# Hymba layer: input projection, short convolutions, gated delta rule, output projection

A Trainium2 kernel in Tile, and a series of changes to it. Each change is traced through the code, then its result is given.

The kernel projects normalised hidden states with split F32R weights into `pj` PSUM tiles, and `post` hands each result to a convolution generator that stores it to DRAM scratch such as `scr`. In the `net` section, `dn_fronts` prepares the matrices of 24 pieces, `inverse` inverts the diagonal blocks of two pieces on GpSimd through `e_in` and `e_out`, and `dn_backs` carries each head's state through its pieces. The generators are interleaved while the program is built: `step` and `pump` use an estimated clock, so a `yield` decides only where instructions stand in program order. DVE keeps that order through `tc.manual_schedule`, other engines may run ready work early, and tile dependences and slots order the rest. A final section multiplies by `w_out`, adds the residual and normalises.

## The inputs

The reference program's inputs, by name, type and shape:

~~~text
x_prompt: float32 [1, 1024, 2048]
x_sample: float32 [1, 64, 2048]
state_conv_a: float32 [1, 1, 2, 1024]
state_conv_qkv: float32 [1, 1, 3, 3072]
state_delta: float32 [1, 1, 8, 128, 128]
meta_tokens: float32 [16, 2048]
norm_w: float32 [1, 2048]
w_in: float32 [1, 2048, 8208]
conv_a_w: float32 [1, 3, 1024]
conv_qkv_w: float32 [1, 4, 3072]
a_log: float32 [1, 8]
dt_bias: float32 [1, 8]
o_norm_w: float32 [1, 128]
w_out: float32 [1, 2048, 2048]
final_norm_w: float32 [2048]
~~~

## The kernel

This version passes the check below. Parts that the changes do not touch are left out, as marked.

~~~python
from collections import deque
from contextlib import ExitStack
import concourse.bass as bass
import concourse.tile as tile
from concourse import mybir
from concourse._compat import with_exitstack
F32 = mybir.dt.float32
F32R = mybir.dt.float32r
BF16 = mybir.dt.bfloat16
I32 = mybir.dt.int32
AF = mybir.ActivationFunctionType
ALU = mybir.AluOpType
PSUM = bass.MemoryType.PSUM
DRAM = bass.MemoryType.DRAM
P = 128
D = 2048
NK = D // P
NM = 16
NS = 64
NP_ = 1024
NH = 8
NCH = 9
NG = 3 * NH
EPS = 1e-6
BIG = 1e4
PIECES = ((0, 336), (336, 384), (720, 384))
PW = 384
KQ, QQ, VQ, ZQ = 0, 1, 2, 3
AB, AC, AX, AZ = 0, 1, 2, 3
# ... lines 30 to 33 left out
K_CW, K_CA, K_SQ, K_SA, K_NW, K_OW, K_AL, K_DT = 0, 96, 120, 192, 208, 224, 225, 233
NKP = 241
class Timed:
    def __init__(self, eng, clk, key, fixed, per):
        self._e, self._c, self._k, self._f, self._p = eng, clk, key, fixed, per
    def __getattr__(self, name):
        fn = getattr(self._e, name)
        def call(out, *a, **k):
            n = 1
            for d in out.shape[1:]:
                n *= d
            c = self._c
            c[self._k] = max(c[self._k], c["pe"]) + self._f + n * self._p
            return fn(out, *a, **k)
        return call
@with_exitstack
def hymba_kernel(ctx: ExitStack, tc: tile.TileContext, hT, x_prompt, x_sample, w_in, w_ba, w_out, cst1, cst2, par,
                 s_delta, fnw, y_p, y_s, o_ca, o_cq, o_dp, o_ds):
    nc = tc.nc
    clk = {"pe": 0.0, "dve": 0.0, "act": 0.0}
    V = Timed(nc.vector, clk, "dve", 0.09, 0.00104)
    S = Timed(nc.scalar, clk, "act", 0.2, 0.00083)
    G, T, Q = nc.gpsimd, nc.tensor, nc.sync
    def mm(out, lhsT, rhs, start, stop):
        n = 1
        for d in rhs.shape[1:]:
            n *= d
        if lhsT.dtype == F32R:
            clk["pe"] += max(n / 2400 + 0.003, 0.107)
        else:
            clk["pe"] += 4 * max(n, lhsT.shape[1]) / 2400
        T.matmul(out, lhsT, rhs, start=start, stop=stop)
    def tr(out, in_, idn):
        clk["pe"] += 0.105
        T.transpose(out, in_, idn)
    dram = ctx.enter_context(tc.tile_pool(name="dram", bufs=1, space=DRAM))
    scr = [[[dram.tile([P, PW], F32, tag=f"s{h}{w}{p}", name=f"scr{h}{w}{p}") for p in range(3)] for w in range(4)]
           for h in range(NH)]
    yscr = [[dram.tile([P, PW], F32, tag=f"y{t}{p}", name=f"yscr{t}{p}") for p in range(3)] for t in range(16)]
    gscr = dram.tile([NH * NCH, P], F32, tag="gscr", name="gscr")
    e_in, e_out = ([dram.tile([1, 61952], F32, tag=f"{n}{i}", name=f"{n}{i}") for i in range(4)]
                   for n in ("e_in", "e_out"))
    knd, atd, qsd = ([dram.tile([P, 3, P], F32, tag=f"{n}{i}", name=f"{n}{i}") for i in range(NG)]
                     for n in ("knd", "atd", "qsd"))
    btd = [dram.tile([64, 3, 64], F32, tag=f"btd{i}", name=f"btd{i}") for i in range(NG)]
    kmd = [dram.tile([P, P], F32, tag=f"kmd{i}", name=f"kmd{i}") for i in range(NH)]
    def strided(t, dims):
        return bass.AP(t.tensor, t.offset, dims)
    def whole(t):
        return strided(t, [[416, P], [4448, 3], [1, P]])
    def blocks(t):
        return strided(t, [[4448, 12], [416, 32], [1, 32]])
    cpool = ctx.enter_context(tc.tile_pool(name="cpool", bufs=1))
    big = ctx.enter_context(tc.tile_pool(name="big", bufs=4))
    wpool = ctx.enter_context(tc.tile_pool(name="wpool", bufs=2))
    pj = ctx.enter_context(tc.tile_pool(name="pj", bufs=4, space=PSUM))
    mix = ctx.enter_context(ExitStack())
    cv = mix.enter_context(tc.tile_pool(name="cv", bufs=2))
    def const(shape, name, dt=F32):
        return cpool.tile(shape, dt, tag=name, name=name)
    pk = const([P, NKP], "pk")
    Q.dma_start(pk, par)
    cst = const([P, NC1], "cst")
    ident = cst[:, C_ID:C_ID + P]
    cah = const([P, 24], "cah")
    owh = const([P, 1], "owh")
    st_q = const([P, 24, 2, 3], "st_q")
    st_a = const([P, 8, 2, 2], "st_a")
    rs0 = const([P, PIECES[0][1]], "rs0")
    gc = const([P, NH, NCH], "gc")
    hb = const([P, NH, NCH], "hb")
    nb = const([P, NH, NCH], "nb")
    nbeg = const([P, NH, NCH], "nbeg")
    kds = const([P, NH, NCH], "kds")
    kdm = const([P, NH], "kdm")
    egl = const([P, NH, NCH], "egl")
    egs = const([P, NH], "egs")
    def rsqrt(y, t, v):
        V.tensor_scalar(t.bitcast(I32), v.bitcast(I32), 1, None, ALU.logical_shift_right)
        V.tensor_scalar(y.bitcast(I32), t.bitcast(I32), -1, 0x5F3759DF, ALU.mult, ALU.add)
        for _ in range(3):
            V.tensor_tensor(t, y, y, ALU.mult)
            V.scalar_tensor_tensor(t, t, -0.5, v, ALU.mult, ALU.mult)
            V.scalar_tensor_tensor(y, t, 1.5, y, ALU.add, ALU.mult)
    def rsqrt_of(pool, v, n, tag):
        y = pool.tile([P, n], F32, tag=tag + "y", name=tag + "y")
        t = pool.tile([P, n], F32, tag=tag + "t", name=tag + "t")
        rsqrt(y, t, v)
        return y
    big0 = big.tile([P, NK, 672], F32R, tag="big0", name="x0", bufs=1)
    xh, xl = [big0[:, :, 0:336]], [big0[:, :, 336:672]]
    raws = [big.tile([P, NK, PW], F32, tag="big", name=f"raw{p}") for p in (0, 1)]
    def x_tiles(p):
        for o, name in ((xh, "xh"), (xl, "xl")):
            o.append(big.tile([P, NK, PW], F32R, tag="big", name=f"{name}{p}"))
# ... lines 129 to 134 left out
    def step(it):
        try:
            d = next(it[1])
        except StopIteration:
            return False
        it[0] = max(clk.values()) + (d or 0.0)
        return True
    def pump():
        moved = True
        while moved:
            moved = False
            for k in list(running):
                if running[k][0] <= clk["pe"]:
                    moved = True
                    if not step(running[k]):
                        del running[k]
        while convs and clk["dve"] - clk["pe"] < 0.7:
            if not step(convs[0]):
                convs.popleft()
    def flush_convs():
        while convs:
            if not step(convs[0]):
                convs.popleft()
    class Weights:
        def __init__(self, specs, shape, *places):
            self.specs, self.shape, self.places = specs, shape, places
            self.bufs = [sum(p[2][i] for p in places) for i in range(2)]
            self.ahead = self.bufs[1]
            self.i = self.n_load = self.n_split = 0
            self.raw, self.out = deque(), deque()
        def room(self, i, kind, dt=F32R):
            pool, tag, bufs = self.places[i % len(self.places)]
            return pool.tile(self.shape, dt, tag=tag + kind, name="w" + kind, bufs=bufs[kind != "r"])
        def load(self):
            wr = self.room(self.n_load, "r", F32)
            Q.dma_start(wr, self.specs[self.n_load])
            self.raw.append(wr)
            self.n_load += 1
        def split(self):
            while self.n_load < min(self.n_split + self.bufs[0], len(self.specs)):
                self.load()
            wr = self.raw.popleft()
            wh = self.room(self.n_split, "h")
            S.copy(wh, wr)
            wl = self.room(self.n_split, "l")
            V.tensor_tensor(wl, wr, wh.bitcast(F32), ALU.subtract)
            self.out.append((wh, wl))
            self.n_split += 1
        def get(self):
            while self.n_split < min(self.i + self.ahead, len(self.specs)):
                self.split()
            self.i += 1
            return self.out.popleft()
    halo = {}
    def keep(w, src, i=0):
        t = cv.tile([P, 3], F32, tag=f"halo{w}{i}", name="halo", bufs=1)
        halo[w, i] = t[:, :src.shape[1]]
        V.tensor_copy(halo[w, i], src)
    def cvt(name, tag="raw"):
        return cv.tile([P, 387 if tag == "raw" else PW], F32, tag=tag, name=name,
                       bufs={"raw": 3, "acc": 2, "ac": 3}[tag])
    def taps(out, raw, n, w, width):
        V.tensor_scalar(out[:, :n], raw[:, 0:n], w[:, 0:1], None, ALU.mult)
        V.scalar_tensor_tensor(out[:, :n], raw[:, 1:1 + n], w[:, 1:2], out[:, :n], ALU.mult, ALU.add)
        yield
        for j in range(2, width):
            V.scalar_tensor_tensor(out[:, :n], raw[:, j:j + n], w[:, j:j + 1], out[:, :n], ALU.mult, ALU.add)
    def z_tile(h, p, ps):
        t = cvt("th")
        if p == 0:
            zr = cvt("zr")
            V.tensor_tensor(zr[:, :320], ps[:, 16:336], rs0[:, 16:336], ALU.mult)
            S.activation(t[:, :320], zr[:, :320], AF.Tanh, scale=0.5)
            yield
            o = cvt("zo", "acc")
            V.scalar_tensor_tensor(o[:, 0:64], t[:, 0:64], 1.0, zr[:, 0:64], ALU.add, ALU.mult)
            V.scalar_tensor_tensor(o[:, P:PW], t[:, 64:320], 1.0, zr[:, 64:320], ALU.add, ALU.mult)
            V.memset(o[:, 64:P], 0.0)
        else:
            o = cvt("zo", "acc")
            S.activation(t[:, :PW], ps[:, :PW], AF.Tanh, scale=0.5)
            V.scalar_tensor_tensor(o, t[:, :PW], 1.0, ps[:, :PW], ALU.add, ALU.mult)
            yield
        Q.dma_start(scr[h][ZQ][p], o)
        done.add((ZQ, h, p))
    def b_tile(h, w, p, ps):
        t24 = {QQ: 0, KQ: 8, VQ: 16}[w] + h
        raw = cvt("raw")
        if p == 0:
            n = 339
            m0 = 12 if w == QQ else 0
            V.tensor_tensor(raw[:, 86:342], ps[:, 80:336], rs0[:, 80:336], ALU.mult)
            V.tensor_tensor(raw[:, 3:67], ps[:, 16:80], rs0[:, 16:80], ALU.mult)
            V.tensor_tensor(raw[:, 70 + m0:86], ps[:, m0:16], rs0[:, m0:16], ALU.mult)
            V.tensor_copy(raw[:, 0:3], pk[:, K_SQ + 3 * t24:K_SQ + 3 * t24 + 3])
            V.memset(raw[:, 67:70 + m0], 0.0)
            V.tensor_copy(st_q[:, t24, 0, :], raw[:, 64:67])
            keep(w, raw[:, 339:342], h % 2)
        else:
            n = PW
            S.copy(raw[:, 3:387], ps[:, :PW])
            V.tensor_copy(raw[:, 0:3], halo[w, h % 2])
            if p == 2:
                V.tensor_copy(st_q[:, t24, 1, :], raw[:, 384:387])
            else:
                keep(w, raw[:, 384:387], h % 2)
        yield
        acc = cvt("acc", "acc")
        yield from taps(acc, raw, n, pk[:, K_CW + 4 * t24:K_CW + 4 * t24 + 4], 4)
        S.activation(raw[:, :n], acc[:, :n], AF.Tanh, scale=0.5)
        yield
        if p == 0:
            o = cvt("co", "acc")
            for d, s, m in ((0, 0, 64), (64, 67, 16), (P, 83, 256)):
                V.scalar_tensor_tensor(o[:, d:d + m], raw[:, s:s + m], 1.0, acc[:, s:s + m], ALU.add, ALU.mult)
            V.memset(o[:, 80:P], 0.0)
        else:
            o = acc
            V.scalar_tensor_tensor(o, raw[:, :PW], 1.0, acc, ALU.add, ALU.mult)
        Q.dma_start(scr[h][w][p], o)
        done.add((w, h, p))
# ... lines 256 to 318 left out
    def post(kind, i, w, p, ps):
        if kind == "a":
            g = a_tile(i, w, p, ps)
        elif w == ZQ:
            g = z_tile(i, p, ps)
        else:
            g = b_tile(i, w, p, ps)
        it = [0.0, g]
        if step(it):
            convs.append(it)
    TILE0 = {("a", AB): 0, ("a", AC): 8, ("a", AX): 16, ("a", AZ): 24,
             ("b", QQ): 32, ("b", KQ): 40, ("b", VQ): 48, ("b", ZQ): 56}
    SKIP = {("a", AB): 16, ("a", AC): 14, ("a", AX): 14, ("a", AZ): 16,
            ("b", QQ): 12, ("b", KQ): 0, ("b", VQ): 0, ("b", ZQ): 16}
    ALLP = (0, 1, 2)
    AORD = (AC, AX, AZ, AB)
    jobs = [("a", j, w, (p,)) for p in ALLP for j in (0, 1) for w in AORD]
    NFIRST = len(jobs) // 3
# ... lines 337 to 341 left out
    YORD = [k for k in range(NK) if k not in (7, 15)] + [15, 7]
    stream = [None]
    def project(js, first=lambda k: None):
        ps = {}
        for j in js:
            for p in j[3]:
                ps[j[:3] + (p,)] = pj.tile([P, 512], F32, tag="pj", name=f"pj{p}")
# ... lines 349 to 362 left out
    def project_all(n):
        for _ in range(n):
            for key, ps in project([jobs.pop(0)]).items():
                post(*key, ps)
    with ExitStack() as pro:
        xs = pro.enter_context(tc.tile_pool(name="xs", bufs=1))
        pp = pro.enter_context(tc.tile_pool(name="pp", bufs=1, space=PSUM))
        one = xs.tile([P, P], F32, tag="one", name="one")
        V.memset(one, 1.0)
        W = stream[0] = Weights(chunks[:12 * NFIRST], [P, 4, P], (wpool, "w", (2, 2)), (xs, "p", (2, 2)))
        def x_load(o, p, k, n):
            a, m = PIECES[p]
            Q.dma_start(o[:, :, :m], hT[:, k:k + n, a:a + m])
        def x_pair(p, i):
            n = PIECES[p][1]
            if p < 2:
                return raws[p][:, 2 * i:2 * i + 2, :n]
            t = xs.tile([P, 2, PW], F32, tag="xr", name="xr", bufs=3)
            x_load(t, p, 2 * i, 2)
            return t
        def x_square(t, acc, i, eng):
            n = t.shape[2]
            d = acc if i == 0 else xs.tile([P, 2, PW], F32, tag="sq", name="sq", bufs=2)
            if eng is S:
                S.activation(d[:, :, :n], t, AF.Square)
            else:
                eng.tensor_tensor(d[:, :, :n], t, t, ALU.mult)
            if i:
                G.tensor_tensor(acc[:, :, :n], acc[:, :, :n], d[:, :, :n], ALU.add)
        def x_rstd(p, acc, out):
            n = PIECES[p][1]
            ps = pp.tile([P, 512], F32, tag="pp", name="ssx")
# ... lines 395 to 399 left out
            v = xs.tile([P, 3], F32, tag="v", name="v")
# ... lines 401 to 405 left out
            dg = xs.tile([P, 3, P], F32, tag="dg", name="dg")
            V.tensor_tensor(dg, ident[:, None, :].to_broadcast([P, 3, P]), r[:, :, None].to_broadcast([P, 3, P]),
                            ALU.mult)
            yield X_LAG[3]
            ps = pp.tile([P, 512], F32, tag="pp", name="rsx")
# ... lines 411 to 414 left out
        def x_split(p, i, t):
            for j in range(2):
                k, n = 2 * i + j, t.shape[2]
                w = pk[:, K_NW + k:K_NW + k + 1]
                S.activation(xh[p][:, k, :n], t[:, j], AF.Copy, scale=w)
                V.scalar_tensor_tensor(xl[p][:, k, :n], t[:, j], w, xh[p][:, k, :n].bitcast(F32), ALU.mult,
                                       ALU.subtract)
        def x_later(p):
            acc = xs.tile([P, 2, PW], F32, tag="acc", name="sqa")
            ahead = deque()
            for i in range(NK):
                while len(ahead) < (3 if p == 2 else 1) and i + len(ahead) < NK:
                    ahead.append(x_pair(p, (i + len(ahead)) % 8))
                t = ahead.popleft()
# ... lines 429 to 432 left out
                if i == 8:
                    yield X_LAG[1]
                    rsb = xs.tile([P, PW], F32, tag="rsb", name="rsb")
                    yield from x_rstd(p, acc, rsb)
                    yield X_LAG[4]
                    if p == 2:
                        x_tiles(2)
                G.tensor_tensor(t, t, rsb[:, None, :].to_broadcast([P, 2, PW]), ALU.mult)
                yield X_LAG[5]
                x_split(p, i - 8, t)
        X_LAG = (0.1, 2.6, 0.0, 3.4, 0.0, 1.8)
# ... lines 444 to 450 left out
        acc = xs.tile([P, 2, PW], F32, tag="acc", name="sqa")
        split = set()
        def first(kc):
            if kc in split:
                return
            split.add(kc)
            for i in (kc // 2, kc // 2 + 1):
                if i < 3:
                    x_square(x_pair(0, i), acc, i, G)
                x_split(0, i, x_pair(0, i))
# ... lines 461 to 471 left out
        def posts(kc):
            if kc == 4:
                for key, ps in held.items():
                    post(*key, ps)
# ... lines 476 to 478 left out
        for p in (1, 2):
            while running:
                clk["pe"] += 0.5
                pump()
# ... lines 483 to 486 left out
    with ExitStack() as pro:
        xs = pro.enter_context(tc.tile_pool(name="gate", bufs=1))
        pp = pro.enter_context(tc.tile_pool(name="pg", bufs=2, space=PSUM))
        wb = xs.tile([P, NK, 16], F32, tag="wb", name="wb")
        Q.dma_start(wb, w_ba)
        project_all(1)
        wbs = xs.tile([P, NK, 32], F32R, tag="wbs", name="wbs")
        S.copy(wbs[:, :, 0:16], wb)
        V.tensor_tensor(wbs[:, :, 16:32], wb, wbs[:, :, 0:16].bitcast(F32), ALU.subtract)
        lg = xs.tile([32, NCH * P], F32, tag="lg", name="lg")
        V.memset(lg[:, 80:P], 0.0)
        for p in range(3):
            a, n = PIECES[p]
            ps = pj.tile([P, 512], F32, tag="pj", name="pjb")
# ... lines 501 to 509 left out
        def gate():
            tl = xs.tile([P, NCH, 32], F32, tag="tl", name="tl")
            for c in range(NCH):
                tp = pp.tile([P, P], F32, tag="pp", name="tp")
# ... lines 514 to 516 left out
            def t72(name):
                return xs.tile([P, NH, NCH], F32, tag=name, name=name)
# ... lines 519 to 525 left out
            V.tensor_scalar(nb, th, -0.5, -0.5, ALU.mult, ALU.add)
            V.tensor_tensor(la, la, pk[:, K_DT:K_DT + 8, None].to_broadcast([P, NH, NCH]), ALU.add)
            ab = t72("ab")
            S.activation(ab, la, AF.Abs)
# ... lines 530 to 543 left out
            ea = xs.tile([P, 8], F32, tag="ea", name="ea")
            S.activation(ea, pk[:, K_AL:K_AL + 8], AF.Exp)
            V.tensor_scalar(ea, ea, -1.0, None, ALU.mult)
            g = t72("g")
            V.tensor_tensor(g, po, ea[:, :, None].to_broadcast([P, NH, NCH]), ALU.mult)
            c2 = xs.tile([P, NC2], F32, tag="c2", name="c2")
            Q.dma_start(c2, cst2)
            yield 2.8
            def summed(col, c0, c1):
                o = pp.tile([P, NH, NCH], F32, tag="pp", name="sm")
                mm(o[:, :, c0:c1], c2[:, col:col + P], g[:, :, c0:c1], True, True)
                return o[:, :, c0:c1]
            V.tensor_copy(gc[:, :, 0:1], summed(C_TRI0, 0, 1))
            V.tensor_copy(gc[:, :, 1:], summed(C_TRI, 1, NCH))
            gl, glm = t72("gl"), xs.tile([P, NH, 1], F32, tag="glm", name="glm")
            V.tensor_copy(gl[:, :, 0:1], summed(C_ONES, 0, 1))
            V.tensor_copy(glm, summed(C_ONEM, 0, 1))
            V.tensor_copy(gl[:, :, 1:], summed(C_ONE, 1, NCH))
            yield 0.3
            tp = pp.tile([P, P], F32, tag="pp", name="tp")
            tr(tp[:72, :], gc.rearrange("p h c -> p (h c)"), ident)
            gr = xs.tile([72, P], F32, tag="gr", name="gr")
            V.tensor_copy(gr, tp[:72, :])
            Q.dma_start(gscr, gr)
            yield 0.3
            S.activation(egl, gl, AF.Exp)
            V.tensor_copy(egs, egl[:, :, 0])
            eg = t72("eg")
            S.activation(eg, gc, AF.Exp)
            V.tensor_tensor(nbeg, eg, nb, ALU.mult)
            V.tensor_tensor(gl, gl, gc, ALU.subtract)
            V.tensor_scalar(gl, gl, 0.0, None, ALU.min)
            S.activation(kds, gl, AF.Exp)
            yield 0.3
            V.tensor_scalar(kds[:, :, 0], kds[:, :, 0], cst[:, C_RS:C_RS + 1], None, ALU.mult)
            V.tensor_tensor(glm, glm, gc[:, :, 0:1], ALU.subtract)
            V.tensor_scalar(glm, glm, 0.0, None, ALU.min)
            S.activation(kdm, glm[:, :, 0], AF.Exp)
            V.tensor_scalar(kdm, kdm, cst[:, C_RM:C_RM + 1], None, ALU.mult)
        running["gate"] = [0.0, gate()]
        project_all(1)
        while running:
            clk["pe"] += 0.5
            pump()
    done.add("gate")
    net = ExitStack()
    dn = net.enter_context(tc.tile_pool(name="dn", bufs=1))
    pd = net.enter_context(tc.tile_pool(name="pd", bufs=3, space=PSUM))
    po_ = net.enter_context(tc.tile_pool(name="po", bufs=1, space=PSUM))
    def tmp(name, tag, bufs, shape=(P, 3, P)):
        return dn.tile(list(shape), F32, tag=tag, name=name, bufs=bufs)
    def psd(name):
        return pd.tile([P, 4, P], F32, tag="pd", name=name)
    b32 = dn.tile([P, 3, P], F32, tag="b32", name="b32")
    b64 = dn.tile([P, 3, P], F32, tag="b64", name="b64")
    V.memset(b32, 0.0)
    V.memset(b64, 0.0)
    for e in e_out:
        Q.dma_start(whole(e), b32)
    def part(t, r, c, n):
        return bass.AP(t.tensor, t.offset + 416 * r + c, [[416, n], [4448, 3], [1, n]])
    def dn_front(h, p):
        f = 3 * h + p
        kq = tmp("kq", "kq", 1, (P, 3, 2, P))
        for i, w in ((0, KQ), (1, QQ)):
            Q.dma_start(kq[:, :, i, :], scr[h][w][p].rearrange("p (c t) -> p c t", t=P))
        gr = tmp("gr", "gr", 1)
        r0 = h * NCH + 3 * p
        Q.dma_start(gr, gscr[None, r0:r0 + 3, :].to_broadcast([P, 3, P]))
        yield 2.1
        c3 = slice(3 * p, 3 * p + 3)
        ss = dn.tile([P, 6], F32, tag="ss", name="ss", bufs=2)
        jk = dn.tile([P, P], BF16, tag="jk", name="jk")
        pq_ = psd("psq")
        for c in range(3):
            tr(pq_[:, c, :], kq[:, c, 1, :], ident)
        for c in range(3):
            S.activation(jk, pq_[:, c, :], AF.Square, accum_out=ss[:, 3 + c:4 + c])
        yield 0.0
        pk_ = psd("psk")
        for c in range(3):
            tr(pk_[:, c, :], kq[:, c, 0, :], ident)
        for c in range(3):
            S.activation(jk, pk_[:, c, :], AF.Square, accum_out=ss[:, c:c + 1])
        V.tensor_scalar(ss, ss, 4 * EPS, None, ALU.add)
        rq = rsqrt_of(dn, ss, 6, "rq")
        cq = scales[f] = dn.tile([P, 12], F32, tag="cq", name="cq", bufs=6)
        V.tensor_scalar(cq[:, 0:3], rq[:, 3:6], float(P) ** -0.5, None, ALU.mult)
        V.tensor_tensor(cq[:, 3:6], hb[:, h, c3], rq[:, 0:3], ALU.mult)
        V.tensor_tensor(rq[:, 3:6], rq[:, 0:3], rq[:, 0:3], ALU.mult)
        V.tensor_tensor(cq[:, 6:9], nbeg[:, h, c3], rq[:, 3:6], ALU.mult)
        V.tensor_tensor(cq[:, 9:12], nb[:, h, c3], rq[:, 3:6], ALU.mult)
        kn = tmp("kn", "kn", 1)
        V.tensor_tensor(kn, pk_[:, 0:3, :], kds[:, h, c3, None].to_broadcast([P, 3, P]), ALU.mult)
        Q.dma_start(knd[f], kn)
        if p == 0:
            km = dn.tile([P, P], F32, tag="km", name="km")
            V.tensor_scalar(km, pk_[:, 0, :], kdm[:, h:h + 1], None, ALU.mult)
            Q.dma_start(kmd[h], km)
        yield 0.0
        bm = tmp("bm", "bm", 1)
        for c in range(3):
            cc = 3 * p + c
            V.scalar_tensor_tensor(bm[:, c, :], gr[:, c, :], gc[:, h, cc:cc + 1], cst[:, C_MS:C_MS + P], ALU.subtract,
                                   ALU.max)
        S.activation(bm, bm, AF.Exp, scale=-1.0)
        at = tmp("at", "at", 1)
        for c in range(3):
            cc = 3 * p + c
            V.scalar_tensor_tensor(at[:, c, :], gr[:, c, :], gc[:, h, cc:cc + 1], cst[:, C_MT:C_MT + P], ALU.subtract,
                                   ALU.min)
        S.activation(at, at, AF.Exp)
        S.activation(gr, gr, AF.Exp)
        if p == 0:
            V.memset(bm[64:P, 0, 0:64], 0.0)
            V.memset(at[0:64, 0, 64:P], 0.0)
        yield 0.0
        bt = tmp("bt", "bt", 1, (64, 3, 64))
        for c in range(3):
            pm = psd("psm")
            mm(pm[:, 0:2, :], kq[:, c, 0, :], kq[:, c, :, :], True, True)
            V.scalar_tensor_tensor(bm[:, c, :], pm[:, 0, :], cq[:, 9 + c:10 + c], bm[:, c, :], ALU.mult, ALU.mult)
            V.tensor_tensor(bt[:, c, :], pm[0:64, 0, 64:P], at[0:64, c, 64:P], ALU.mult)
            V.tensor_tensor(at[:, c, :], pm[:, 1, :], at[:, c, :], ALU.mult)
            yield 0.0
        V.tensor_tensor(kq[:, :, 1, :], kq[:, :, 1, :], gr, ALU.mult)
        yield 0.2
        Q.dma_start(whole(e_in[f % 4]), bm)
        Q.dma_start(btd[f], bt)
        Q.dma_start(atd[f], at)
        Q.dma_start(qsd[f], kq[:, :, 1, :])
    def inverse(g):
        eT = dn.tile([24, 32, 32], F32, tag="eT", name="eT")
        sl = [(2 * g + i) % 4 for i in range(2)]
        for i, e in enumerate(sl):
            G.dma_start(eT[12 * i:12 * i + 12], blocks(e_in[e]))
        G.memset(eT.rearrange("m a b -> m (a b)")[:, 0:1024:33], 1.0)
        tm = dn.tile([24, 240], F32, tag="tm", name="tm")
        for j in range(1, 31):
            n = 31 - j
            t = tm[:, 0:n * j].rearrange("m (i r) -> m i r", r=j)
            G.tensor_tensor(t, eT[:, j + 1:32, j:j + 1].to_broadcast([24, n, j]),
                            eT[:, j:j + 1, 0:j].to_broadcast([24, n, j]), ALU.mult)
            G.tensor_tensor(eT[:, j + 1:32, 0:j], eT[:, j + 1:32, 0:j], t, ALU.add)
        for i, e in enumerate(sl):
            G.dma_start(blocks(e_out[e]), eT[12 * i:12 * i + 12])
        pool_free[0] = inv_done[g] = max(clk["pe"] + EL[0], pool_free[0]) + EL[1]
    EL = (5.0, 40.0)
    def dn_fronts():
        for f in range(NG):
            h, p = divmod(f, 3)
            while f % 2 == 0 and f - backs[0] >= 4:
                yield 1.0
            while not {(KQ, h, p), (QQ, h, p)} <= done:
                yield 1.0
            yield from dn_front(h, p)
            if f % 2:
                inverse(f // 2)
    def dn_backs():
        for f in range(NG):
            h, p = divmod(f, 3)
            while f // 2 not in inv_done or not {(VQ, h, p), (ZQ, h, p)} <= done:
                yield 1.0
            if inv_done[f // 2] > clk["pe"]:
                yield inv_done[f // 2] - max(clk.values())
            yield from dn_back(h, p)
            backs[0] += 1
    def dn_back(h, p):
        f = 3 * h + p
        cq = scales.pop(f)
        tn = tmp("tn", "tn", 1)
        Q.dma_start(tn, whole(e_out[f % 4]))
        for r in (32, 96):
            Q.dma_start(b32[r:r + 32, :, r - 32:r], part(e_in[f % 4], r, r - 32, 32))
        vT = tmp("vT", "tb", 2)
        Q.dma_start(vT.rearrange("p c t -> p (c t)"), scr[h][VQ][p])
        kq = tmp("kq", "kqb", 1, (P, 3, 2, P))
        Q.dma_start(kq[:, :, 0, :], scr[h][KQ][p].rearrange("p (c t) -> p c t", t=P))
        Q.dma_start(b64[0:64, :, 64:P], btd[f])
        kn = tmp("kn", "knb", 1)
        Q.dma_start(kn, knd[f])
        if p == 0:
            km = dn.tile([P, P], F32, tag="kmb", name="km")
            Q.dma_start(km, kmd[h])
            s = dn.tile([P, P], F32, tag="s", name="s0", bufs=2)
            Q.dma_start(s, s_delta[h])
            state[h] = s
        at = tmp("at", "atb", 1)
        Q.dma_start(at, atd[f])
        Q.dma_start(kq[:, :, 1, :], qsd[f])
        yield 2.5
        ti = tmp("ti", "ti", 1)
        V.transpose(ti.rearrange("p c t -> p (c t)"), tn.rearrange("p c t -> p (c t)"))
        yield 0.3
        px = psd("psx")
        for c in range(3):
            mm(px[:, c, :], b32[:, c, :], ti[:, c, :], True, True)
        x = tmp("x", "tb", 2)
        S.copy(x, px[:, 0:3, :])
        yield 0.3
        py = psd("psy")
        for c in range(3):
            mm(py[:, c, :], tn[:, c, :], x[:, c, :], True, True)
        V.tensor_tensor(ti, ti, py[:, 0:3, :], ALU.add)
        pv = psd("psv")
        for c in range(3):
            tr(pv[:, c, :], vT[:, c, :], ident)
        vb = tmp("vb", "vb", 1)
        V.tensor_tensor(vb, pv[:, 0:3, :], cq[:, 3:6, None].to_broadcast([P, 3, P]), ALU.mult)
        zg = tmp("zg", "tb", 2)
        Q.dma_start(zg.rearrange("p c t -> p (c t)"), scr[h][ZQ][p])
        yield 0.3
        po = po_.tile([P, 4, P], F32, tag="po", name="po")
        for c in range(3):
            cc = 3 * p + c
            s = state[h]
            pr = psd("psr")
            r = dn.tile([P, P], F32, tag="u", name="r", bufs=2)
            if cc == 0:
                mm(pr[0:64, 0, :], kq[:, c, 0, 0:64], s, True, True)
                V.tensor_copy(r[64:128], vb[64:128, 0, :])
                V.scalar_tensor_tensor(r[0:64], pr[0:64, 0, :], cq[0:64, 6:7], vb[0:64, 0, :], ALU.mult, ALU.add)
            else:
                mm(pr[:, 0, :], kq[:, c, 0, :], s, True, True)
                V.scalar_tensor_tensor(r, pr[:, 0, :], cq[:, 6 + c:7 + c], vb[:, c, :], ALU.mult, ALU.add)
# ... lines 769 to 771 left out
            u = dn.tile([P, P], F32, tag="u1", name="u1", bufs=1)
# ... lines 773 to 781 left out
            u = dn.tile([P, P], F32, tag="u", name="u", bufs=2)
            S.copy(u, pu[:, 0, :])
            yield 1.05
            pn = psd("psn")
            mm(pn[:, 0, :], kn[:, c, :], u, True, True)
            if cc == 0:
                mm(pn[:, 1, :], km, u, True, True)
            sn = dn.tile([P, P], F32, tag="s", name="sn", bufs=2)
            if cc == 0:
                so = dn.tile([P, P], F32, tag="u", name="so", bufs=2)
# ... lines 792 to 802 left out
        ss = dn.tile([P, 3], F32, tag="so2", name="so2", bufs=2)
        jk = dn.tile([P, P], BF16, tag="jk", name="jk")
# ... lines 805 to 808 left out
        V.tensor_scalar(ss, ss, EPS, None, ALU.add)
        ro = rsqrt_of(dn, ss, 3, "ro")
        V.tensor_tensor(ro, ro, cq[:, 0:3], ALU.mult)
        on = tmp("on", "tb", 2)
        V.tensor_tensor(on, po[:, 0:3, :], ro[:, :, None].to_broadcast([P, 3, P]), ALU.mult)
        yield 3.2
        pot = psd("pot")
# ... lines 816 to 823 left out
        done.add(("y", 8 + h, p))
    backs = [0]
    running["front"] = [0.0, dn_fronts()]
    running["back"] = [0.0, dn_backs()]
# ... lines 828 to 832 left out
    def y_tiles(p):
        if p == 1:
            y0, yh = None, big.tile([P, NK, PW], F32R, tag="big", name="yh1")
        else:
            y0 = big.tile([P, NK, 672], F32R, tag="big0", name=f"yh{p}", bufs=1)
            yh, yl = y0[:, :, 0:PW], y0[:, :, 256:640]
        if p:
            yl = big.tile([P, NK, PW], F32R, tag="big", name=f"yl{p}")
        ys[p] = (yh, yl, y0)
    def y_loads(p, order, room, depth):
        m = 320 if p == 0 else PW
        ahead = deque()
        for i, k in enumerate(order):
            while len(ahead) < depth and i + len(ahead) < NK:
                j = order[i + len(ahead)]
                while ("y", j, p) not in done:
                    yield 1.0
                yr = room()
# ... lines 851 to 867 left out
    def h_tile(p):
        hres[p] = big.tile([P, 3, D], F32, tag="big", name=f"hres{p}")
    def h_load(p, t, n):
        ns = slice(n * 512, (n + 1) * 512)
        r, src, _ = rows[p][t]
        Q.dma_start(hres[p][:r, t, ns], src[:, ns])
    def products(o, p, t, k, wh, wl, first, last):
        yh, yl = ys[p][:2]
        ts = slice(t * P, (t + 1) * P)
        mm(o, yh[:, k, ts], wh, first, False)
        if p or t:
            mm(o, yl[:, k, ts], wh, False, False)
        mm(o, yh[:, k, ts], wl, False, last)
    def block(p, n, weights, order):
        pool = pj if n % 2 else pj2
        ps = [pool.tile([P, 512], F32, tag="pj", name=f"po{t}") for t in range(3)]
        for i, k in enumerate(order):
            wh, wl = weights(i)
            for t in range(3):
                products(ps[t], p, t, k, wh, wl, i == 0, i == NK - 1)
            if i in (4, 7, 10):
                h_load(p, i // 3 - 1, n)
            pump()
        return ps
    project_all(len(jobs) - 1)
    while running:
        clk["pe"] += 0.5
        pump()
    net.close()
    ob = ctx.enter_context(tc.tile_pool(name="ob", bufs=1, side="right"))
    pj2 = ctx.enter_context(tc.tile_pool(name="pj2", bufs=4, space=PSUM))
    W = Weights([w_out[n, k] for p in range(3) for n in range(4) for k in (range(NK) if p or n else YORD)
                 if p < 2 or n < 3], [P, 512], (ob, "wo", (5, 4)))
    yroom = lambda: ob.tile([P, PW], F32, tag="yr", name="yr", bufs=3)
# ... lines 902 to 908 left out
    def late(i):
        return W.get()
    def first_weights(i):
        while ready[0] < min(i + 2, NK):
            step(y0)
        return W.get()
# ... lines 915 to 919 left out
    of = ctx.enter_context(tc.tile_pool(name="of", bufs=1))
    fw = of.tile([P, D], F32, tag="fw", name="fw")
    def evac(p, t, n, ps, ssq):
        ns = slice(n * 512, (n + 1) * 512)
        r, hr = rows[p][t][0], hres[p]
        if r == NS:
            sl = of.tile([NS, 512], F32, tag="sl", name="sl")
            S.copy(sl, ps[NS:P, :])
            V.tensor_tensor(hr[:NS, t, ns], ps[:NS, :], hr[:NS, t, ns], ALU.add)
            V.tensor_tensor(hr[:NS, t, ns], hr[:NS, t, ns], sl, ALU.add)
        else:
            V.tensor_tensor(hr[:, t, ns], ps, hr[:, t, ns], ALU.add)
        jk = of.tile([P, 512], BF16, tag="jk", name="jk")
        S.activation(jk[:r], hr[:r, t, ns], AF.Square, accum_out=ssq[:r, t, n:n + 1])
    def finish(p, t, ssq, spread=0):
        r, _, dst = rows[p][t]
        hr = hres[p]
        sv = of.tile([P, 1], F32, tag="sv", name="sv", bufs=2)
        if r < P:
            V.memset(sv, 1.0)
        V.tensor_reduce(sv[:r], ssq[:r, t, :], mybir.AxisListType.X, ALU.add)
        V.tensor_scalar(sv, sv, 1.0 / D, EPS, ALU.mult, ALU.add)
        ri = rsqrt_of(of, sv, 1, "rf")
# ... lines 943 to 953 left out
    FIN = 0.6
    last = []
    def after(p, ssq):
# ... lines 957 to 961 left out
        else:
            y0 = ys[2][2]
            wa = big.tile([P, 12, 512], F32R, tag="big", name="wa")
            wb = big.tile([P, 12, 512], F32R, tag="big", name="wb")
            for k in range(NK):
                wr = ob.tile([P, 512], F32, tag="wq", name="wq", bufs=2)
# ... lines 968 to 978 left out
    for p in range(3):
        ssq = of.tile([P, 3, 4], F32, tag="ssq", name="ssq", bufs=2)
        if p == 0:
            y_tiles(1)
            h_tile(1)
            running["y1"] = [0.0, y_loads(1, range(NK), yroom, 3)]
            Q.dma_start(fw, fnw[None, :].to_broadcast([P, D]))
        elif p == 2:
            h_tile(2)
        for n in range(4):
            if p == 2 and n == 3:
                while running:
                    clk["pe"] += 0.5
                    pump()
                for t in range(3):
                    h_load(p, t, n)
                for t in range(3):
                    ps = pj.tile([P, 512], F32, tag="pj", name=f"po{t}")
# ... lines 997 to 1009 left out
        if p < 2:
            while running:
                clk["pe"] += 0.5
                pump()
# ... lines 1014 to 1034 left out
def kernel(**inputs):
# ... lines 1036 to 1039 left out
    def cols(v, n):
        v = v.reshape(-1, n, P)
        return np.ascontiguousarray(v.transpose(2, 1, 0)).reshape(P, -1)
# ... lines 1043 to 1059 left out
    for name, v in ins.items():
        v = np.ascontiguousarray(v)
        arrays[f"in_{name}"] = v
        args.append(nc.dram_tensor(f"in_{name}", v.shape, mybir.dt.from_np(v.dtype), kind="ExternalInput").ap())
    for name, shape in outs:
        args.append(nc.dram_tensor(f"out_{name}", shape, F32, kind="ExternalOutput").ap())
    with tile.TileContext(nc) as tc:
        with tc.manual_schedule(engines={mybir.EngineType.DVE}):
            hymba_kernel(tc, *args)
    r = run_bass_kernel_spmd(nc, [arrays], core_ids=[0]).results[0]
# ... lines 1070 to 1076 left out
~~~

## The check

Each version is built for the chip and then run in the instruction-level simulator with its race detector on. The run must end, and the outputs must be finite and agree with the reference within bounds. A version can fail by a data race (a PSUM bank conflict among them), a semaphore race, a deadlock, NaN or inf, wrong values, a read of memory that it has not written, or a refusal by the build. The simulator fills memory that was never written with NaN and refuses most reads of bytes that still belong to an earlier tile. Tile gives a tile its slot at its first write; tiles of one tag take their slots in the order in which the code first writes them, while other ready work may be reordered; a deadlock over slots is found when the kernel is built.

## Change 1, to the kernel above

~~~diff
--- before.py
+++ after.py
@@ -71,7 +71,7 @@
            for h in range(NH)]
     yscr = [[dram.tile([P, PW], F32, tag=f"y{t}{p}", name=f"yscr{t}{p}") for p in range(3)] for t in range(16)]
     gscr = dram.tile([NH * NCH, P], F32, tag="gscr", name="gscr")
-    e_in, e_out = ([dram.tile([1, 61952], F32, tag=f"{n}{i}", name=f"{n}{i}") for i in range(4)]
+    e_in, e_out = ([dram.tile([1, 61952], F32, tag=f"{n}{i}", name=f"{n}{i}") for i in range(6)]
                    for n in ("e_in", "e_out"))
     knd, atd, qsd = ([dram.tile([P, 3, P], F32, tag=f"{n}{i}", name=f"{n}{i}") for i in range(NG)]
                      for n in ("knd", "atd", "qsd"))
@@ -214,9 +214,10 @@
             o = cvt("zo", "acc")
             S.activation(t[:, :PW], ps[:, :PW], AF.Tanh, scale=0.5)
             V.scalar_tensor_tensor(o, t[:, :PW], 1.0, ps[:, :PW], ALU.add, ALU.mult)
-            yield
         Q.dma_start(scr[h][ZQ][p], o)
         done.add((ZQ, h, p))
+        if p:
+            yield
     def b_tile(h, w, p, ps):
         t24 = {QQ: 0, KQ: 8, VQ: 16}[w] + h
         raw = cvt("raw")
@@ -587,6 +588,7 @@
             pump()
     done.add("gate")
     net = ExitStack()
+    net.enter_context(tc.manual_schedule(engines={mybir.EngineType.SP}))
     dn = net.enter_context(tc.tile_pool(name="dn", bufs=1))
     pd = net.enter_context(tc.tile_pool(name="pd", bufs=3, space=PSUM))
     po_ = net.enter_context(tc.tile_pool(name="po", bufs=1, space=PSUM))
@@ -610,7 +612,7 @@
         gr = tmp("gr", "gr", 1)
         r0 = h * NCH + 3 * p
         Q.dma_start(gr, gscr[None, r0:r0 + 3, :].to_broadcast([P, 3, P]))
-        yield 2.1
+        yield 4.0
         c3 = slice(3 * p, 3 * p + 3)
         ss = dn.tile([P, 6], F32, tag="ss", name="ss", bufs=2)
         jk = dn.tile([P, P], BF16, tag="jk", name="jk")
@@ -668,13 +670,13 @@
             yield 0.0
         V.tensor_tensor(kq[:, :, 1, :], kq[:, :, 1, :], gr, ALU.mult)
         yield 0.2
-        Q.dma_start(whole(e_in[f % 4]), bm)
+        Q.dma_start(whole(e_in[f % 6]), bm)
         Q.dma_start(btd[f], bt)
         Q.dma_start(atd[f], at)
         Q.dma_start(qsd[f], kq[:, :, 1, :])
     def inverse(g):
         eT = dn.tile([24, 32, 32], F32, tag="eT", name="eT")
-        sl = [(2 * g + i) % 4 for i in range(2)]
+        sl = [(2 * g + i) % 6 for i in range(2)]
         for i, e in enumerate(sl):
             G.dma_start(eT[12 * i:12 * i + 12], blocks(e_in[e]))
         G.memset(eT.rearrange("m a b -> m (a b)")[:, 0:1024:33], 1.0)
@@ -692,7 +694,7 @@
     def dn_fronts():
         for f in range(NG):
             h, p = divmod(f, 3)
-            while f % 2 == 0 and f - backs[0] >= 4:
+            while f % 2 == 0 and f - backs[0] > 4:
                 yield 1.0
             while not {(KQ, h, p), (QQ, h, p)} <= done:
                 yield 1.0
@@ -712,9 +714,9 @@
         f = 3 * h + p
         cq = scales.pop(f)
         tn = tmp("tn", "tn", 1)
-        Q.dma_start(tn, whole(e_out[f % 4]))
+        Q.dma_start(tn, whole(e_out[f % 6]))
         for r in (32, 96):
-            Q.dma_start(b32[r:r + 32, :, r - 32:r], part(e_in[f % 4], r, r - 32, 32))
+            Q.dma_start(b32[r:r + 32, :, r - 32:r], part(e_in[f % 6], r, r - 32, 32))
         vT = tmp("vT", "tb", 2)
         Q.dma_start(vT.rearrange("p c t -> p (c t)"), scr[h][VQ][p])
         kq = tmp("kq", "kqb", 1, (P, 3, 2, P))
@@ -731,7 +733,7 @@
         at = tmp("at", "atb", 1)
         Q.dma_start(at, atd[f])
         Q.dma_start(kq[:, :, 1, :], qsd[f])
-        yield 2.5
+        yield 4.0
         ti = tmp("ti", "ti", 1)
         V.transpose(ti.rearrange("p c t -> p (c t)"), tn.rearrange("p c t -> p (c t)"))
         yield 0.3
~~~

The change enlarges `e_in` and `e_out` to six entries with a matching index and gate, puts the SP queue in program order for the `net` section, lengthens two yields and moves the `z_tile` yield after its store. Two things are to be checked: whether no SP transfer waits on work that needs a later SP transfer, and whether an entry's last reader precedes its reuse under `f - backs[0] > 4`.

For `p` above 0, `z_tile` now writes `o`, issues `Q.dma_start(scr[h][ZQ][p], o)` and only then yields, so a posted piece gives back its `acc` slot through a store already on SP. `convs` runs one generator at a time, and a `b_tile` takes `acc` only after its first yield. Of the two slots, one may stay with that `b_tile` while posted pieces pass through the other. In the `net` section, `load` runs at most `bufs[0]` raw tiles ahead of `split`, so the split that frees a raw slot is coded first. `dn_fronts` and `dn_backs` wait on `done` and `inv_done`, which are set after the stores and `inverse` are issued. The slots that their loads take were last used by code already issued. Each of these waits points backwards.

For even `f`, the gate leaves `backs[0]` at least `f - 4`, so backs through `f - 5` are fully issued. Front `f` reuses the entry of `f - 6`, and front `f + 1` that of `f - 5`; the loads of `tn` and `b32` from both stand earlier. Pieces `f - 4` to `f + 1` are live: six entries, and six `cq` slots.

Verdict: it passes the check.

Result: the version passed the check.

## Change 2, on top of change 1

~~~diff
--- before.py
+++ after.py
@@ -214,10 +214,9 @@
             o = cvt("zo", "acc")
             S.activation(t[:, :PW], ps[:, :PW], AF.Tanh, scale=0.5)
             V.scalar_tensor_tensor(o, t[:, :PW], 1.0, ps[:, :PW], ALU.add, ALU.mult)
+            yield
         Q.dma_start(scr[h][ZQ][p], o)
         done.add((ZQ, h, p))
-        if p:
-            yield
     def b_tile(h, w, p, ps):
         t24 = {QQ: 0, KQ: 8, VQ: 16}[w] + h
         raw = cvt("raw")
@@ -612,7 +611,7 @@
         gr = tmp("gr", "gr", 1)
         r0 = h * NCH + 3 * p
         Q.dma_start(gr, gscr[None, r0:r0 + 3, :].to_broadcast([P, 3, P]))
-        yield 4.0
+        yield 2.1
         c3 = slice(3 * p, 3 * p + 3)
         ss = dn.tile([P, 6], F32, tag="ss", name="ss", bufs=2)
         jk = dn.tile([P, P], BF16, tag="jk", name="jk")
@@ -733,7 +732,7 @@
         at = tmp("at", "atb", 1)
         Q.dma_start(at, atd[f])
         Q.dma_start(kq[:, :, 1, :], qsd[f])
-        yield 4.0
+        yield 2.5
         ti = tmp("ti", "ti", 1)
         V.transpose(ti.rearrange("p c t -> p (c t)"), tn.rearrange("p c t -> p (c t)"))
         yield 0.3
~~~

The change moves the `z_tile` yield for later pieces back before the store of `o`, and shortens the yields after the loads in `dn_front` and `dn_back`, keeping SP in program order. Two things are to be checked: whether no SP transfer ahead of that store depends on the `acc` slot it releases, and whether the loads in `dn_front` and `dn_back` can complete in their new SP positions.

`cvt` gives tag `acc` two slots. In `z_tile`, pieces 1 and 2 write `o` in the step that `post` takes and now yield before `Q.dma_start(scr[h][ZQ][p], o)`. Piece 0 yields earlier, after its `Tanh`, with no `o` yet. When `project_all` has posted pieces 0, 1 and 2 of a `ZQ` job in a row, both slots are held, and `convs` is stepped from its front: piece 0 writes `o` and issues its store, then piece 1 issues its store, then piece 2.

SP keeps that order inside `net`. Store 0 needs piece 0's `scalar_tensor_tensor` into `o`. That instruction needs a third `acc` slot. A slot is free only after store 1 or store 2, and both stand behind store 0 on SP. No member of this circle can move.

The loads in `dn_front` and most of those in `dn_back` use single-slot tags such as `kq`, `gr` and `tn`, whose earlier users belong to the preceding run of the same generator; the shorter yields leave that unchanged. The stuck write also holds up DVE, so later projections stop and the `big` slots stay taken.

Verdict: it deadlocks.

Result: the version deadlocked.

~~~text
DeadlockException: Deadlock detected!
Tile hres0_19868 (needed by I-19992, InstDMACopy from kernel.py::874) is waiting for a slot of tag 'big' of pool 'big' (bufs=4); all of that tag's slots are held by xh1_354, xh2_1520, xl1_355, xl2_1521.
Tile zo_3967 (needed by I-3968, InstTensorScalarPtr from kernel.py::47) is waiting for a slot of tag 'acc' of pool 'cv' (bufs=2); all of that tag's slots are held by zo_3927, zo_3931.
If the tiles on a line above must be live at the same time, raise bufs= for their tag or give some of them another tag.
  line 1067, in kernel: with tile.TileContext(nc) as tc:
~~~

## Change 3, to the kernel above

~~~diff
--- before.py
+++ after.py
@@ -71,7 +71,7 @@
            for h in range(NH)]
     yscr = [[dram.tile([P, PW], F32, tag=f"y{t}{p}", name=f"yscr{t}{p}") for p in range(3)] for t in range(16)]
     gscr = dram.tile([NH * NCH, P], F32, tag="gscr", name="gscr")
-    e_in, e_out = ([dram.tile([1, 61952], F32, tag=f"{n}{i}", name=f"{n}{i}") for i in range(4)]
+    e_in, e_out = ([dram.tile([1, 61952], F32, tag=f"{n}{i}", name=f"{n}{i}") for i in range(6)]
                    for n in ("e_in", "e_out"))
     knd, atd, qsd = ([dram.tile([P, 3, P], F32, tag=f"{n}{i}", name=f"{n}{i}") for i in range(NG)]
                      for n in ("knd", "atd", "qsd"))
@@ -668,13 +668,13 @@
             yield 0.0
         V.tensor_tensor(kq[:, :, 1, :], kq[:, :, 1, :], gr, ALU.mult)
         yield 0.2
-        Q.dma_start(whole(e_in[f % 4]), bm)
+        Q.dma_start(whole(e_in[f % 6]), bm)
         Q.dma_start(btd[f], bt)
         Q.dma_start(atd[f], at)
         Q.dma_start(qsd[f], kq[:, :, 1, :])
     def inverse(g):
         eT = dn.tile([24, 32, 32], F32, tag="eT", name="eT")
-        sl = [(2 * g + i) % 4 for i in range(2)]
+        sl = [(2 * g + i) % 6 for i in range(2)]
         for i, e in enumerate(sl):
             G.dma_start(eT[12 * i:12 * i + 12], blocks(e_in[e]))
         G.memset(eT.rearrange("m a b -> m (a b)")[:, 0:1024:33], 1.0)
@@ -692,7 +692,7 @@
     def dn_fronts():
         for f in range(NG):
             h, p = divmod(f, 3)
-            while f % 2 == 0 and f - backs[0] >= 4:
+            while f % 2 == 0 and f - backs[0] > 4:
                 yield 1.0
             while not {(KQ, h, p), (QQ, h, p)} <= done:
                 yield 1.0
~~~

The change gives `e_in` and `e_out` six entries, indexes them by six in `dn_front` and `inverse`, and relaxes the gate in `dn_fronts` to `f - backs[0] > 4`. Two things are to be checked: whether `dn_back` reads for each `f` the entries that `dn_front` and `inverse` wrote for it, and whether the six `cq` slots cover all fronts that the gate lets run ahead.

`dn_front` stores `bm` to `e_in[f % 6]`, and `inverse` reads and writes the entries `(2 * g + i) % 6`. For `f` = 4 that is entry 4 in `e_in` and, through `inverse(2)`, entry 4 in `e_out`. `dn_back` still has `Q.dma_start(tn, whole(e_out[f % 4]))` and `part(e_in[f % 4], r, r - 32, 32)`, so for `f` = 4 it loads entry 0. Entry 0 belongs to `f` = 0 and later to `f` = 6, never to 4. The numbers agree only for `f` 0 to 3 and 12 to 15; piece 1 of head 1 is the first to get another piece's blocks in `tn`, `b32` and `ti`, and `state[h]` carries the damage on.

The gate leaves `backs[0]` at least `f - 4` for even `f`. Pieces `f - 4` to `f + 1` hold a `cq` tile, six for `bufs=6`, so that place holds.

Entries 0 to 3 have all been written before they are loaded, and the dependences on them are tracked. The loads are therefore finite and ordered, but for 16 of the 24 pieces they bring the wrong matrices.

Verdict: it gives wrong values.

Result: the version gave wrong values.

~~~text
output 0 (1, 1024, 2048): relative error 6.662e-02 (under 2e-2 is asked for); farthest at (0, 860, 338): -0.0483197458088398 for 0.4953921139240265
output 1 (1, 64, 2048): relative error 6.943e-02 (under 2e-2 is asked for); farthest at (0, 61, 1319): -0.06540362536907196 for -0.6853193640708923
output 2 (1, 1, 2, 1024): relative error 6.726e-07 (under 2e-2 is asked for); farthest at (0, 0, 0, 827): -0.6027969121932983 for -0.6028008460998535
output 3 (1, 1, 3, 3072): relative error 4.483e-07 (under 2e-2 is asked for); farthest at (0, 0, 0, 2069): -1.797911286354065 for -1.797909140586853
output 4 (1, 1, 8, 128, 128): relative error 3.129e-01 (under 2e-2 is asked for); farthest at (0, 0, 7, 37, 73): -0.8515979051589966 for -0.2473067045211792
[cut]
~~~

## Change 4, on top of change 1

~~~diff
--- before.py
+++ after.py
@@ -214,10 +214,9 @@
             o = cvt("zo", "acc")
             S.activation(t[:, :PW], ps[:, :PW], AF.Tanh, scale=0.5)
             V.scalar_tensor_tensor(o, t[:, :PW], 1.0, ps[:, :PW], ALU.add, ALU.mult)
+            yield
         Q.dma_start(scr[h][ZQ][p], o)
         done.add((ZQ, h, p))
-        if p:
-            yield
     def b_tile(h, w, p, ps):
         t24 = {QQ: 0, KQ: 8, VQ: 16}[w] + h
         raw = cvt("raw")
@@ -588,7 +587,6 @@
             pump()
     done.add("gate")
     net = ExitStack()
-    net.enter_context(tc.manual_schedule(engines={mybir.EngineType.SP}))
     dn = net.enter_context(tc.tile_pool(name="dn", bufs=1))
     pd = net.enter_context(tc.tile_pool(name="pd", bufs=3, space=PSUM))
     po_ = net.enter_context(tc.tile_pool(name="po", bufs=1, space=PSUM))
@@ -612,7 +610,7 @@
         gr = tmp("gr", "gr", 1)
         r0 = h * NCH + 3 * p
         Q.dma_start(gr, gscr[None, r0:r0 + 3, :].to_broadcast([P, 3, P]))
-        yield 4.0
+        yield 2.1
         c3 = slice(3 * p, 3 * p + 3)
         ss = dn.tile([P, 6], F32, tag="ss", name="ss", bufs=2)
         jk = dn.tile([P, P], BF16, tag="jk", name="jk")
@@ -733,7 +731,7 @@
         at = tmp("at", "atb", 1)
         Q.dma_start(at, atd[f])
         Q.dma_start(kq[:, :, 1, :], qsd[f])
-        yield 4.0
+        yield 2.5
         ti = tmp("ti", "ti", 1)
         V.transpose(ti.rearrange("p c t -> p (c t)"), tn.rearrange("p c t -> p (c t)"))
         yield 0.3
~~~

The change removes the SP manual schedule from `net`, moves the `z_tile` yield back before its store and shortens two yields, keeping six `e_in` and `e_out` entries. Two things are to be checked: whether `dn_front`, `inverse` and `dn_back` select the same entry for each `f`, and whether the gate `f - backs[0] > 4` keeps live entries and `cq` tiles within their six slots.

`dn_front` stores `bm` to `e_in[f % 6]`. After each odd `f`, `inverse(f // 2)` uses `(2 * g + i) % 6`, which for `i` 0 and 1 gives the entries of `f - 1` and `f`. `dn_back` loads `e_out[f % 6]` and `e_in[f % 6]`. For `f` = 4 all three select 4, and for `f` = 6 all select 0.

At even `f` the gate passes once `backs[0]` is at least `f - 4`, so all code of back `f - 5` is already issued. Front `f + 1` takes the entry of `f - 5`, front `f` that of `f - 6`, and both have had their last reader. `f - 4` to `f + 1` stay live: six entries and six `cq` tiles for `bufs=6`.

`z_tile` again yields before its store, so pieces 1 and 2 can hold both `acc` slots while piece 0 wants one. Their stores are coded behind piece 0's, but only DVE is held to program order. Each store depends on its own finished `o`, so as ready work it can go first on SP and free a slot.

Verdict: it passes the check.

Result: the version passed the check.

## Change 5, on top of change 4

~~~diff
--- before.py
+++ after.py
@@ -668,7 +668,7 @@
             yield 0.0
         V.tensor_tensor(kq[:, :, 1, :], kq[:, :, 1, :], gr, ALU.mult)
         yield 0.2
-        Q.dma_start(whole(e_in[f % 6]), bm)
+        Q.dma_start(whole(e_in[f % 4]), bm)
         Q.dma_start(btd[f], bt)
         Q.dma_start(atd[f], at)
         Q.dma_start(qsd[f], kq[:, :, 1, :])
~~~

The change makes `dn_front` store `bm` to `e_in[f % 4]`, where it stored it to `e_in[f % 6]`. Two things are to be checked: whether `inverse` and the `b32` loads of `dn_back` read for each `f` the entry that holds its `bm`, and whether each entry of `e_in` keeps its `bm` until its last reader under the gate `f - backs[0] > 4`.

`dn_front` now stores `bm` to `e_in[f % 4]`, so its 24 calls write entries 0, 1, 2 and 3 only. `inverse` still takes `(2 * g + i) % 6`. For `g` = 0 that is 0 and 1, for `g` = 1 it is 2 and 3, and both pairs match the stores of fronts 0 to 3. For `g` = 2, `sl` is `[4, 5]`, while fronts 4 and 5 stored to entries 0 and 1. The zero fill at the start goes to `e_out` alone, so no printed line writes `e_in[4]`. `G.dma_start(eT[12 * i:12 * i + 12], blocks(e_in[e]))` then reads twelve 32 × 32 blocks of memory that was never written, which the simulator holds as NaN.

The second place is broken too. With `backs[0]` at 0, `4 - 0 > 4` is false, so front 4 may overwrite entry 0 before back 0 has loaded `b32` from it. That fault only puts finite, wrong blocks into `b32` and stops nothing. The load into `eT` in `inverse(2)` is where unwritten bytes are met.

Verdict: it produces NaN or inf.

Result: the version produced NaN or inf.

~~~text
NonfiniteError: e_in4_208 has 12288 nan elements, 100%
~~~

## Change 6, on top of change 4

~~~diff
--- before.py
+++ after.py
@@ -674,7 +674,7 @@
         Q.dma_start(qsd[f], kq[:, :, 1, :])
     def inverse(g):
         eT = dn.tile([24, 32, 32], F32, tag="eT", name="eT")
-        sl = [(2 * g + i) % 6 for i in range(2)]
+        sl = [(2 * g + i) % 4 for i in range(2)]
         for i, e in enumerate(sl):
             G.dma_start(eT[12 * i:12 * i + 12], blocks(e_in[e]))
         G.memset(eT.rearrange("m a b -> m (a b)")[:, 0:1024:33], 1.0)
~~~

The change makes `inverse` compute its entry numbers `sl` modulo 4, where it computed them modulo 6. Two things are to be checked: whether `e_out[f % 6]` holds the inverse for `f` when `dn_back` loads `tn`, and whether the `e_in` entries that `inverse` reads into `eT` hold the `bm` blocks that `dn_front` stored for the same pair.

For `f` = 4, `dn_back` executes `Q.dma_start(tn, whole(e_out[f % 6]))` and reads entry 4. The inverse of that pair comes from `inverse(2)`, whose `sl` is now `[0, 1]`, so its results go to `e_out[0]` and `e_out[1]`. No `g` yields 4 or 5 modulo 4. Entries 4 and 5 keep what `Q.dma_start(whole(e), b32)` put there while `b32` was all zero. `tn` is therefore zero for `f` = 4 and 5, and so are `ti`, `px`, `x` and `py`; a true block would carry the ones that `G.memset` sets on the diagonal.

Fronts 4 and 5 stored `bm` to `e_in[4]` and `e_in[5]`. `inverse(2)` reads entries 0 and 1, which still hold the blocks of fronts 0 and 1, since front 6 is coded after it. The pair read is the wrong one as well.

For `f` = 6, `inverse(3)` works on entries 2 and 3, and `e_out[0]`, which back 6 loads, keeps the inverse for `f` = 0 until `inverse(4)` rewrites it. All these bytes were written, so the run is finite and ordered, and the outputs are built on wrong matrices.

Verdict: it gives wrong values.

Result: the version gave wrong values.

~~~text
output 0 (1, 1024, 2048): relative error 2.170e-01 (under 2e-2 is asked for); farthest at (0, 476, 624): 0.0037676761858165264 for 1.4977024793624878
output 1 (1, 64, 2048): relative error 4.031e-02 (under 2e-2 is asked for); farthest at (0, 61, 1452): -2.3526201248168945 for -1.855628252029419
output 2 (1, 1, 2, 1024): relative error 6.726e-07 (under 2e-2 is asked for); farthest at (0, 0, 0, 827): -0.6027969121932983 for -0.6028008460998535
output 3 (1, 1, 3, 3072): relative error 4.483e-07 (under 2e-2 is asked for); farthest at (0, 0, 0, 2069): -1.797911286354065 for -1.797909140586853
output 4 (1, 1, 8, 128, 128): relative error 7.775e-01 (under 2e-2 is asked for); farthest at (0, 0, 7, 121, 88): -4.602712877499471e-09 for 1.2692642211914062
[cut]
~~~
